# A change to a kernel

A Trainium2 kernel in Tile for eight cores. Each change is traced through the code before it is run; then its result is given, and at the end why.

## The inputs

From the reference program:

~~~python
D_MODEL = 1024
BATCH = 1
SEQ = 256
DEPTH = 1
D_PLE = 256
D_ATTN = D_MODEL // 2
HEAD_DIM = 64
N_ATTN_HEADS = D_ATTN // HEAD_DIM
D_POOL = D_MODEL - D_ATTN
POOL_WINDOWS = (2, 4, 8, 16)
N_POOL_GROUPS = len(POOL_WINDOWS)
POOL_GROUP_DIM = D_POOL // N_POOL_GROUPS
D_MIX = D_ATTN + D_POOL
D_IN_PROJ = 3 * D_ATTN + D_POOL
MOBA_BLOCK = 256
MOBA_TOPK = 3
Q_CHUNK = 64
REL_BUCKETS = 32
REL_MAX_DIST = 128
N_EXPERT_GROUPS = 4
EXPERTS_PER_GROUP = 8
D_EXPERT = 512
TOP_K_INNER = 2
RMS_EPS = 1e-6
kernel_name = "hymba_moba_pool_hiermoe_block"
_drawn_inputs = setup_float32
def setup_float32(seed: int = 0) -> dict:
    key = jax.random.key(0)
    ks = jax.random.split(key, 24)
    f32 = jnp.float32
    nrm = lambda k, shape, s: jax.random.normal(k, shape, f32) * s
    L, G, E = DEPTH, N_EXPERT_GROUPS, EXPERTS_PER_GROUP
    return {
        "x": nrm(ks[0], (BATCH, SEQ, D_MODEL), 1.0),
        "p": nrm(ks[1], (DEPTH, BATCH, SEQ, D_PLE), 1.0),
        "g_mix": 1.0 + nrm(ks[2], (L, D_MODEL), 0.05),
        "w_in": nrm(ks[3], (L, D_MODEL, D_IN_PROJ), D_MODEL ** -0.5),
        "w_pool": nrm(ks[4], (L, N_POOL_GROUPS, POOL_GROUP_DIM, POOL_GROUP_DIM), POOL_GROUP_DIM ** -0.5),
        "pool_scale": 1.0 + nrm(ks[5], (L, D_POOL), 0.1),
        "w_out": nrm(ks[6], (L, D_MIX, D_MODEL), D_MIX ** -0.5),
        "rel_bias": nrm(ks[7], (REL_BUCKETS, N_ATTN_HEADS), 0.5),
        "g_ffn": 1.0 + nrm(ks[8], (L, D_MODEL), 0.05),
        "w_r1": nrm(ks[9], (L, D_MODEL, G), D_MODEL ** -0.5),
        "b_r1": nrm(ks[10], (L, G), 0.01),
        "w_r2": nrm(ks[11], (L, G, D_MODEL, E), D_MODEL ** -0.5),
        "b_r2": nrm(ks[12], (L, G, E), 0.01),
        "w_gate": nrm(ks[13], (L, G, E, D_MODEL, D_EXPERT), D_MODEL ** -0.5),
        "w_up": nrm(ks[14], (L, G, E, D_MODEL, D_EXPERT), D_MODEL ** -0.5),
        "w_down": nrm(ks[15], (L, G, E, D_EXPERT, D_MODEL), D_EXPERT ** -0.5),
        "g_ple": 1.0 + nrm(ks[16], (L, D_MODEL), 0.05),
        "w_ple_proj": nrm(ks[17], (L, D_PLE, D_MODEL), D_PLE ** -0.5),
        "w_ple_gate": nrm(ks[18], (L, D_MODEL, D_MODEL), D_MODEL ** -0.5),
        "g_final": 1.0 + nrm(ks[19], (D_MODEL,), 0.05),
    }
def setup_float32(seed=0):
    import zlib
    import numpy as np
    out = dict(_drawn_inputs(seed))
    spreads = {}
    factors = {'b_r1': 8.0, 'b_r2': 3.13, 'g_ple': 7.163}
    for name, (base, spread) in spreads.items():
        noise = np.random.default_rng([zlib.crc32(name.encode()), seed]).standard_normal(out[name].shape)
        drawn = base * np.exp(spread * noise) if base else spread * noise
        out[name] = __import__('jax').numpy.asarray(drawn.astype(out[name].dtype))
    for name, factor in factors.items():
        out[name] = (out[name] * factor).astype(out[name].dtype)
    return out
def setup_inputs():
    return {k: jnp.asarray(v).astype(jnp.bfloat16) for k, v in setup_float32(0).items()}
~~~

## The kernel

This version passes the check below. Lines that stand in the diff are not repeated here, as marked.

~~~python
from contextlib import ExitStack
import numpy as np
import ml_dtypes
import concourse.bass as bass
import concourse.tile as tile
from concourse import mybir
BF = mybir.dt.bfloat16
F32 = mybir.dt.float32
ALU = mybir.AluOpType
ACT = mybir.ActivationFunctionType
AX = mybir.AxisListType
GROUPS = [list(range(8))]
ALL = ("core_a", "core_b", "hbm")
EPS = 1e-6
NEG = -1e30
CAP = 64
# ... lines 17 to 23 stand in the diff
        "w_gate": (None, None, ALL, None, None),
        "w_up": (None, None, ALL, None, None),
        "w_down": (None, None, ALL, None, None),
    }
def _rel_bucket(n):
    n = np.maximum(n, 0)
    nf = np.maximum(n, 1).astype(np.float32)
    large = 16 + (np.log(nf / np.float32(16)) / np.float32(np.log(8.0)) * 16).astype(np.int32)
# ... lines 32 to 44 stand in the diff
        for to in range(256):
            lo = max(to + 1 - w, 0)
            for ti in range(lo, to + 1):
                band[g, ti // 2, ti % 2, pos(to)] += 1.0 / (to + 1 - lo)
            band[g, to // 2, to % 2, pos(to)] -= 1.0
    p = np.arange(128)
    cb = np.zeros((128, 256), np.float32)
    for b in range(2):
        for a in range(16):
            cb[a::16, 32 * b + 2 * a + b] = 1.0
    cb[:, 64:128] = np.arange(64) - 256
    cb[:, 128:256] = (p[:, None] % 32 == p[None, :] % 32) / 1024.0
    return oh.astype(bf), band.reshape(512, 512).astype(bf), cb.astype(bf)
def kernel(tc, ins, outs):
    nc = tc.nc
    oh_np, band_np, cb_np = _tables()
    oh_d = nc.inline_tensor(oh_np, name="c_onehot")
    band_d = nc.inline_tensor(band_np, name="c_band")
    cb_d = nc.inline_tensor(cb_np, name="c_bf")
    x_d, out_d = ins["x"], outs[0]
    ET = mybir.EngineType
    ET_ALL = [ET.PE, ET.Activation, ET.DVE, ET.SP, ET.Pool]
    with (
        tc.sbuf_pool(name="sb", bufs=1) as sb,
        tc.psum_pool(name="ps", bufs=7) as pp,
        tc.psum_pool(name="ps2", bufs=1) as pp2,
        tc.manual_schedule(engines={ET.PE, ET.Activation, ET.DVE, ET.SP}),
        ExitStack() as es,
    ):
        def T(shape, dt=BF, name=None, tag=None):
            return sb.tile(shape, dt, name=name, tag=tag or name)
        def PS(name, dt=F32):
            n = 512 if dt == F32 else 1024
            return pp.tile([128, n], dt, name=name, tag="ps")
        R1 = T([128, 2, 1024], name="R1")
        H2 = T([128, 2, 1024], name="H2")
# ... lines 81 to 88 stand in the diff
        ident = T([128, 128], name="ident")
# ... lines 90 to 95 stand in the diff
            if len(stream) >= DEPTH:
                tc.add_manual_dep(i.ins, stream[-DEPTH].ins.name, mybir.DependencyInfo(mybir.DependencyClass.Sync, mybir.DependencyReason.DATA))
            stream.append(i)
        grow = T([8, 2, 128], name="grow")
        gp.dma_start(out=grow[:, 0, :], in_=ins["g_mix"][0].rearrange("(k p) -> k p", p=128))
        oh = T([33, 512], name="oh")
        gp.dma_start(out=oh[:], in_=oh_d[:, :])
        xs = T([128, 2, 1024], name="xs")
        xr = x_d[0].rearrange("(p b) d -> p b d", b=2)
        for i in range(4):
            ld(xs[:, :, bass.ts(i, 256)], xr[:, :, bass.ts(i, 256)])
        pid_a = act.partition_id()
        wi = T([128, 8, 4, 64], name="wi")
# ... lines 109 to 129 stand in the diff
            ld(wo[0:64, 0, :], wod[bass.ds(pid_s * 64, 64), :])
# ... lines 131 to 146 stand in the diff
                           ins["w_down"][0, e, 0].rearrange("(f p) d -> p f d", p=128)[:, 2 * h:2 * h + 2, bass.ts(q, 256)])
            for k in range(8):
                for h in range(2):
                    ld(wpg[:, k, bass.ts(h, 512)], ins["w_ple_gate"][0, bass.ts(k, 128), bass.ts(h, 512)])
        relb = T([33, 1], name="relb")
        dve.memset(relb[:], NEG)
        gp.dma_start(out=relb[0:32, :], in_=ins["rel_bias"][:, :])
        gp.dma_start(out=grow[:, 1, :], in_=ins["g_ple"][0].rearrange("(k p) -> k p", p=128))
        cb = T([128, 256], name="cb")
        gp.dma_start(out=cb[:], in_=cb_d[:, :])
        flip = T([128, 128], name="flip")
        gp.affine_select(flip[:], ones[:], pattern=[[1, 128]], compare_op=ALU.is_equal, fill=0.0, base=-127, channel_multiplier=1)
        mhalf = T([128, 2], F32, name="mhalf")
        gp.memset(mhalf[:], -0.5)
        def rsq(out, in_):
            return gp.tensor_tensor(out, in_, mhalf[:, 0:out.shape[-1]], ALU.pow)
        E = [cb[:, 32 * b:32 * b + 32] for b in range(2)]
        iotam = cb[:, 64:128]
        qmat = T([128, 128], F32, name="qmat")
        id8 = T([128, 128], name="id8")
# ... lines 167 to 177 stand in the diff
        for dt in range(8):
# ... lines 179 to 198 stand in the diff
                o = o_ps[h, b] = PS("o_ps")
                mm(o[:], lhsT=id8[:], rhs=xs[:, b, bass.ts(h, 512)], start=True, stop=False)
# ... lines 201 to 218 stand in the diff
        dve.tensor_tensor(kT[:], qk_ps[64:128, 0:256], rsB[64:128, :], ALU.mult)
        vu = T([128, 2, 128], name="vu")
        for b in range(2):
            act.activation(vu[:, b, :], vu_ps[:, 128 * b:128 * b + 128], ACT.Copy, scale=rs1[:, b:b + 1])
        wpl = T([64, 128], name="wpl")
        psc = T([128, 1], name="psc")
        pscf = T([128, 1], F32, name="pscf")
        wr1 = T([128, 8, 4], name="wr1")
        wr2 = T([128, 4, 8, 8], name="wr2")
        gfc = T([128, 8], name="gfc")
        wrg = T([128, 8, 36], F32, name="wrg")
        rbias = T([32, 36], name="rbias")
        g4 = T([4, 2, 256], name="g4")
# ... lines 232 to 238 stand in the diff
            gp.dma_start(out=psc[:], in_=ins["pool_scale"][0].rearrange("(p o) -> p o", o=1), allow_slow_non_contiguous=True)
            gp.tensor_copy(qmat[:], cb[:, 128:256])
            gp.dma_start(out=wr1[:], in_=ins["w_r1"][0].rearrange("(p k) g -> p k g", p=128))
            gp.dma_start(out=wr2[:], in_=ins["w_r2"][0].rearrange("g (p k) e -> p g k e", p=128))
            gp.dma_start(out=gfc[:], in_=ins["g_ffn"][0].rearrange("(p k) -> p k", p=128))
            gp.tensor_copy(pscf[:], psc[:])
            gp.dma_start(out=rbias[:, 0:4], in_=ins["b_r1"][0:1, :].broadcast_to([32, 4]))
            gp.dma_start(out=rbias[:, 4:36], in_=ins["b_r2"][0].rearrange("(o g) e -> o (g e)", o=1).broadcast_to([32, 32]))
            gp.dma_start(out=g4[:, 0, :], in_=ins["g_ffn"][0].rearrange("(j c) -> j c", j=4))
            gp.dma_start(out=g4[:, 1, :], in_=ins["g_final"].rearrange("(j c) -> j c", j=4))
            gp.affine_select(sel[:], ones[0:4, :], pattern=[[1, 128]], compare_op=ALU.is_ge, fill=0.0, base=0, channel_multiplier=-32)
            gp.affine_select(sel[:], sel[:], pattern=[[-1, 128]], compare_op=ALU.is_ge, fill=0.0, base=31, channel_multiplier=32)
            gp.affine_select(ltri[:], ones[:], pattern=[[1, 128]], compare_op=ALU.is_gt, fill=0.0, base=0, channel_multiplier=-1)
# ... lines 252 to 259 stand in the diff
                mm(s_ps[bq][:, 128 * bk:128 * bk + 128], lhsT=qT[:, 128 * bq:128 * bq + 128],
                   rhs=kT[:, 128 * bk:128 * bk + 128], start=True, stop=False)
                mm(s_ps[bq][:, 128 * bk:128 * bk + 128], lhsT=flip[:], rhs=toes[bq][bk], start=False, stop=True)
        pl_ps = PS("pl_ps")
# ... lines 264 to 275 stand in the diff
            pe = T([128, 256], name=f"pe{bq}")
# ... lines 277 to 299 stand in the diff
            mm(a_ps[0:64, 0:256], lhsT=vu[:, bk, 0:64], rhs=PT[:, bk, :], start=bk == 0, stop=bk == 1)
        aT = T([64, 256], name="aT")
        dve.tensor_copy(aT[:], a_ps[0:64, 0:256])
        for h in range(2):
            for b in range(2):
                mm(o_ps[h, b][:], lhsT=aT[:, bass.ts(b, 128)], rhs=wo[0:64, 0, bass.ts(h, 512)], start=False, stop=True)
                eng = act.copy if b == 0 else dve.tensor_copy
                eng(P1[:, b, bass.ts(h, 512)], o_ps[h, b][:])
        for h in range(2):
            n = cc.remote_dma_broadcast_einops(R1[:, :, bass.ts(h, 512)], P1[:, :, bass.ts(h, 512)], remote_sem=sem_r1[h],
                                               rearrange="R (S a) b f -> S (R a) b f", sizes={"a": 16})
            cc.wait_inc(sem_r1[h], n, acquire=[R1[:, :, bass.ts(h, 512)]])
        gp_ps = PS("gp_ps", BF)
        nc.tensor.transpose(gp_ps[:, 0:8], grow[:, 1, :], ident[0:8, 0:8])
        dve.tensor_copy(gcf[:, 8:16], gp_ps[:, 0:8])
        gf_ps = PS("gf_ps")
        mm(gf_ps[:], lhsT=sel[:], rhs=g4[:].rearrange("j a c -> j (a c)"), start=True, stop=True)
        act.copy(gff[:].rearrange("p a c -> p (a c)"), gf_ps[:])
        x1_ps = [PS("x1_ps"), PS("x1_ps")]
        x1 = T([128, 256], F32, name="x1")
        ss2 = T([128, 1], F32, name="ss2")
        x1Tr_ps = PS("x1Tr_ps")
        R1s = R1[:].rearrange("p b (m k) -> p b k m", k=8)
        for h in range(2):
            for j in range(2 * h, 2 * h + 2):
                for b in range(2):
                    mm(x1_ps[h][32 * j:32 * j + 32, 0:256], lhsT=E[b], rhs=R1[:, b, bass.ts(j, 256)], start=b == 0, stop=b == 1)
            hs = slice(64 * h, 64 * h + 64)
            act.activation(junk[hs, 0:256], x1_ps[h][hs, 0:256], ACT.Square, accum_out=ss2[hs, :])
        for k in range(8):
            for b in range(2):
                mm(x1Tr_ps[:, bass.ts(k, 32)], lhsT=R1s[:, b, k, :], rhs=E[b], start=b == 0, stop=b == 1)
        x1Tr = T([128, 8, 32], F32, name="x1Tr")
        dve.tensor_copy(x1Tr[:].rearrange("p k t -> p (k t)"), x1Tr_ps[:, 0:256])
        lg_ps = PS("lg_ps")
        ssq = PS("ssq")
        mm(ssq[:, 0:1], lhsT=qmat[:], rhs=ss2[:], start=True, stop=True)
        for k in range(8):
            mm(lg_ps[0:32, 0:36], lhsT=x1Tr[:, k, :], rhs=wrg[:, k, :], start=k == 0, stop=k == 7)
        x1T_ps = PS("x1T_ps")
# ... lines 340 to 357 stand in the diff
        dve.tensor_reduce(nm1[:], lg[:, 0:4], AX.X, ALU.max, negate=True)
        e1 = T([32, 4], F32, name="e1")
        s1 = T([32, 1], F32, name="s1")
        act.activation(e1[:], lg[:, 0:4], ACT.Exp, bias=nm1[:], accum_out=s1[:])
        ng = T([32, 4], F32, name="ng")
        dve.tensor_scalar(ng[:], lg[:, 0:4], nm1[:], 0.0, ALU.add, ALU.is_lt)
        lm = T([32, 4, 8], F32, name="lm")
        dve.scalar_tensor_tensor(lm[:], ng[:].unsqueeze(2).broadcast_to([32, 4, 8]), NEG, lg[:, 4:36].rearrange("t (g e) -> t g e", g=4), ALU.mult, ALU.add)
        lmf = lm[:].rearrange("t g e -> t (g e)")
        top = T([32, 8], F32, name="top")
        dve.max(top[:], lmf)
        dm = T([32, 32], F32, name="dm")
# ... lines 370 to 375 stand in the diff
        den2 = T([32, 1], F32, name="den2")
        dve.scalar_tensor_tensor(exm[:], lmf, top[:, 1:2], ex[:], ALU.is_ge, ALU.mult, accum_out=den2[:])
        rd2 = T([32, 1], F32, name="rd2")
        dve.reciprocal(rd2[:], den2[:])
        gt = T([32, 8, 4], F32, name="gt")
# ... lines 381 to 389 stand in the diff
        dve.tensor_scalar(mk[:], G[:], 0.0, None, ALU.is_gt)
        pos_ps = PS("pos_ps")
        mkf = mk[:].rearrange("p b e -> p (b e)")
        mm(pos_ps[:, 0:4], lhsT=ltri[:], rhs=mkf[:, 0:4], start=True, stop=True)
        mm(pos_ps[:, 4:8], lhsT=ltri[:], rhs=mkf[:, 4:8], start=True, stop=False)
        mm(pos_ps[:, 4:8], lhsT=ones[:], rhs=mkf[:, 0:4], start=False, stop=True)
        posm = T([128, 8], F32, name="posm")
        dve.scalar_tensor_tensor(posm[:], mkf, -256.0, pos_ps[:, 0:8], ALU.mult, ALU.add)
        mm(pos_ps[:, 8:12], lhsT=ones[:], rhs=mkf[:, 0:4], start=True, stop=False)
        mm(pos_ps[:, 8:12], lhsT=ones[:], rhs=mkf[:, 4:8], start=False, stop=True)
        gh = T([128, 2, 4], F32, name="gh")
        gp.tensor_scalar(gh[:], G[:], 0.5, None, ALU.mult)
        OH = T([128, 8, CAP], name="OH")
        dve.tensor_tensor(OH[:], iotam.unsqueeze(1).broadcast_to([128, 8, CAP]), posm[:].unsqueeze(2).broadcast_to([128, 8, CAP]), ALU.is_equal)
        Pg = T([128, 8, CAP], name="Pg")
        gp.tensor_tensor(Pg[:], OH[:], gh[:].rearrange("p b e -> p (b e)").unsqueeze(2).broadcast_to([128, 8, CAP]), ALU.mult)
        xtra = T([128, 2, 1024], name="xtra", tag="P1")
        gp.memset(xtra[:], 0.0)
        hd = T([128, 8, 256], name="hd")
        cmax = T([128, 1], F32, name="cmax")
        cnt = T([128, 1], mybir.dt.int32, name="cnt")
        dve.tensor_reduce(cmax[:], pos_ps[:, 8:12], AX.X, ALU.max)
        dve.tensor_copy(cnt[:], cmax[:])
        def dispatch(hd, OH):
            OHb = OH[:].rearrange("p (b e) s -> p b (e s)", b=2)
            for st in range(2):
                for k in range(2):
                    d_ps = PS("d_ps")
                    for i in range(4):
                        for b in range(2):
                            mm(d_ps[:, bass.ts(i, 128)], lhsT=H2[:, b, bass.ts(4 * k + i, 128)], rhs=OHb[:, b, bass.ts(st, 128)], start=b == 0, stop=b == 1)
                    eng = act.copy if k == 0 else dve.tensor_copy
                    eng(hd[:, 4 * k:4 * k + 4, bass.ts(st, 128)], d_ps[:].rearrange("p (i s) -> p i s", i=4))
        def expert(e, hd, hid):
            gu = []
            for w in (wg, wu):
                ps_ = PS("gu_ps")
                gu.append(ps_)
                for dt in range(8):
                    for ft in range(4):
                        mm(ps_[:, 64 * ft:64 * ft + 64], lhsT=w[:, e, dt, bass.ts(ft, 128)], rhs=hd[:, dt, bass.ts(e, 64)],
                           start=dt == 0 and ft == 0, stop=dt == 7 and ft == 3)
            th = T([128, 256], F32, name=f"th{e % 2}")
            act.activation(th[:], gu[0][:, 0:256], ACT.Tanh, scale=0.5)
            tg = T([128, 256], F32, name=f"tg{e % 2}")
            dve.scalar_tensor_tensor(tg[:], th[:], 1.0, gu[0][:, 0:256], ALU.add, ALU.mult)
            dve.tensor_tensor(hid[:, e].rearrange("p f s -> p (f s)"), tg[:], gu[1][:, 0:256], ALU.mult)
        def combine_matrix(C, Pg):
            c_ps = PS("c_ps", BF)
            for st in range(2):
                for b in range(2):
                    nc.tensor.transpose(c_ps[:, 256 * st + 128 * b:256 * st + 128 * b + 128],
                                        Pg[:, 4 * b + 2 * st:4 * b + 2 * st + 2, :].rearrange("p e s -> p (e s)"), ident[:])
            act.copy(C[:].rearrange("p s t -> p (s t)"), c_ps[:, 0:512])
        def down(q, hid, ysb):
            y2_ps = PS("y2_ps")
            for st in range(2):
                for ft in range(4):
                    for ei in range(2):
# ... lines 449 to 455 stand in the diff
                for st in range(2):
                    mm(m_ps[:, bass.ts(b, 256)], lhsT=C[:, st, bass.ts(b, 128)], rhs=ysb[:, st, :], start=st == 0, stop=st == 1)
            return m_ps
        dispatch(hd, OH)
        hid = T([128, 4, 4, CAP], name="hid")
        C = T([128, 2, 256], name="C")
        pj = T([128, 256], name="pj")
        for e in range(4):
# ... lines 464 to 474 stand in the diff
            posx = T([128, npass, 4, 2], F32, name="posx", tag="pe0")
            gx = T([128, npass, 4, 2], F32, name="gx", tag="pe1")
            for r in range(npass):
                dve.tensor_scalar(posx[:, r], posm[:].rearrange("p (b e) -> p e b", b=2), float(-CAP * (r + 1)), None, ALU.add)
                dve.tensor_copy(gx[:, r], gh[:].rearrange("p b e -> p e b"))
            wdx = wu[:, 1].rearrange("p a c -> p (a c)").rearrange("p (f d) -> p f d", f=4)
            with tc.For_i(0, npass, 1) as r, tc.For_i(0, 4, 1) as e:
                act.dma_start(out=wg[:, 0], in_=ins["w_gate"][0, bass.ds(e, 1), 0].rearrange("o (k p) f -> p (o k) f", p=128))
                act.dma_start(out=wu[:, 0], in_=ins["w_up"][0, bass.ds(e, 1), 0].rearrange("o (k p) f -> p (o k) f", p=128))
                act.dma_start(out=wdx, in_=ins["w_down"][0, bass.ds(e, 1), 0].rearrange("o (f p) d -> p (o f) d", p=128))
                OHx = T([128, 2, CAP], name="OHx", tag="dg0")
                Pgx = T([128, 2, CAP], name="Pgx", tag="dg1")
                pe_, ge_ = (t[:, bass.ds(r, 1), bass.ds(e, 1), :].rearrange("p o q b -> p (o q b)").unsqueeze(2).broadcast_to([128, 2, CAP]) for t in (posx, gx))
                dve.tensor_tensor(OHx[:], iotam.unsqueeze(1).broadcast_to([128, 2, CAP]), pe_, ALU.is_equal)
                dve.tensor_tensor(Pgx[:], OHx[:], ge_, ALU.mult)
                d_ps = PS("d_ps")
                for dt in range(8):
                    for b in range(2):
                        mm(d_ps[:, bass.ts(dt, CAP)], lhsT=H2[:, b, bass.ts(dt, 128)], rhs=OHx[:, b, :], start=b == 0, stop=b == 1)
                hdx = T([128, 8, CAP], name="hdx", tag="xtra_hd")
                dve.tensor_copy(hdx[:].rearrange("p k s -> p (k s)"), d_ps[:])
                hidx = T([128, 1, 4, CAP], name="hidx", tag="xtra_hid")
                expert(0, hdx, hidx)
                c_ps = PS("c_ps", BF)
                for b in range(2):
# ... lines 500 to 506 stand in the diff
                        mm(y2_ps[0:64, :], lhsT=hidx[:, 0, ft, :], rhs=wdx[:, ft, bass.ts(h, 512)], start=ft == 0, stop=ft == 3)
                    act.copy(ysx[:, bass.ts(h, 512)], y2_ps[0:64, :])
                for h in range(2):
                    for b in range(2):
                        m_ps = PS("m_ps")
                        mm(m_ps[:], lhsT=Cx[:, bass.ts(b, 128)], rhs=ysx[:, bass.ts(h, 512)], start=True, stop=True)
                        dve.tensor_tensor(xtra[:, b, bass.ts(h, 512)], m_ps[:], xtra[:, b, bass.ts(h, 512)], ALU.add)
        x2 = T([128, 256], F32, name="x2")
        ss3 = T([128, 1], F32, name="ss3")
        x2gT = T([128, 8, 32], name="x2gT")
        def post(q):
            R3 = R3s[q]
            sl = slice(32 * q, 32 * q + 32)
            x2_ps = PS("x2_ps")
            for b in range(2):
                mm(x2_ps[sl, 0:256], lhsT=E[b], rhs=R3[:, b, :], start=b == 0, stop=b == 1)
            x2T_ps = PS("x2T_ps")
            for i in range(2):
                for b in range(2):
                    mm(x2T_ps[:, bass.ts(i, 32)], lhsT=R3[:, b, bass.ts(i, 128)], rhs=E[b], start=b == 0, stop=b == 1)
            dve.tensor_tensor(x2[sl, :], x2_ps[sl, 0:256], x1[sl, :], ALU.add)
            act.activation(junk[sl, 0:256], x2[sl, :], ACT.Square, accum_out=ss3[sl, :])
            for i in range(2):
                dt = 2 * q + i
                dve.scalar_tensor_tensor(x2gT[:, dt, :], x2T_ps[:, bass.ts(i, 32)], gcf[:, 8 + dt:9 + dt], x1g[:, dt, :], ALU.mult, ALU.add)
        gl_ps = pp2.tile([128, 512], F32, name="gl_ps", tag="gl")
# ... lines 533 to 559 stand in the diff
        post(3)
        for dt in range(3, 6):
            gl(dt)
        sp = PS("sp")
        mm(sp[:, 0:1], lhsT=qmat[:], rhs=ss3[:], start=True, stop=True)
        t3 = T([128, 1], F32, name="t3")
        dve.tensor_scalar(t3[:], sp[:, 0:1], EPS, 4.0, ALU.add, ALU.mult)
        rs3 = T([128, 1], F32, name="rs3")
        rsq(rs3[:], t3[:])
        for dt in range(6, 8):
            gl(dt)
        x2p = T([128, 256], name="x2p")
        dve.tensor_tensor(x2p[:], x2[:], pj[:], ALU.add)
        th3 = T([128, 256], name="th3")
        act.activation(th3[:], gl_ps[:, 0:256], ACT.Tanh, scale=rs3[:])
        g3 = T([128, 256], name="g3")
        dve.tensor_tensor(g3[:], th3[:], pj[:], ALU.mult)
        x3 = T([128, 256], name="x3")
        dve.tensor_tensor(x3[:], g3[:], x2p[:], ALU.add)
        x3g = T([128, 256], name="x3g")
        dve.tensor_tensor(x3g[:], x3[:], gfin, ALU.mult)
        ss4 = T([128, 1], F32, name="ss4")
        act.activation(junk[:, 0:256], x3[:], ACT.Square, accum_out=ss4[:])
        sp4 = PS("sp4")
        mm(sp4[:, 0:1], lhsT=qmat[:], rhs=ss4[:], start=True, stop=True)
        t4 = T([128, 1], F32, name="t4")
        dve.tensor_scalar(t4[:], sp4[:, 0:1], EPS, None, ALU.add)
        rs4 = T([128, 1], F32, name="rs4")
        rsq(rs4[:], t4[:])
        ob = T([128, 256], name="ob")
        dve.tensor_scalar(ob[:], x3g[:], rs4[:], None, ALU.mult)
        for j in range(4):
            n = cc.remote_dma_broadcast_einops(OA[32 * j:32 * j + 32], ob[32 * j:32 * j + 32, :], remote_sem=sem_oa[j], repeat="R p f -> S p R f")
            cc.wait_inc(sem_oa[j], n, acquire=[OA[32 * j:32 * j + 32]])
        for j in range(4):
            eng = nc.sync if j % 2 == 0 else nc.scalar
            eng.dma_start(out=out_d[0].rearrange("(r t) d -> t r d", t=32)[:, :, bass.ts(j, 256)], in_=OA[32 * j:32 * j + 32, :, :])
~~~

## The check

Each version is built for the chip and then run in the instruction-level simulator with its race detector on. The run must end, and the outputs must be finite and agree with the reference within bounds. A version can fail by a data race, a semaphore race, a deadlock, NaN or inf, wrong values, a read of memory that it has not written, or a refusal by the build. The simulator fills memory that was never written with NaN and refuses most reads of bytes that still belong to an earlier tile. Tile gives a tile its slot at its first write; tiles of one tag take their slots in the order in which the code first writes them, while other ready work may be reordered; a deadlock over slots is found when the kernel is built.

## Change 1, to the kernel above

~~~diff
--- before.py
+++ after.py
@@ -17,7 +17,7 @@
 DEPTH = 6
 def input_shard_spec():
     return {
-        "p": (None, None, ALL, None),
+        "w_ple_proj": (None, None, ALL),
         "w_pool": (None, ("core_a", "core_b"), "hbm", None),
         "pool_scale": (None, ("core_a", "core_b")),
         "rel_bias": (None, ALL),
@@ -32,13 +32,11 @@
     return np.where(n < 16, n, np.minimum(large, 31))
 def _tables():
     bf = ml_dtypes.bfloat16
-    oh = np.zeros((33, 2, 256), np.float32)
-    for k, off in enumerate((0, 1)):
-        dist = 2 * (127 - np.arange(256)) + off
-        bk = _rel_bucket(dist)
-        for i in range(256):
-            oh[bk[i] if dist[i] >= 0 else 32, k, i] = 1.0
-    oh = oh.reshape(33, 512)
+    oh = np.zeros((33, 512), np.float32)
+    dist = 255 - np.arange(512)
+    bk = _rel_bucket(dist)
+    for n in range(512):
+        oh[bk[n] if dist[n] >= 0 else 32, n] = 1.0
     band = np.zeros((4, 128, 2, 256), np.float32)
     pos = lambda tok: (tok % 2) * 128 + tok // 2
     for g, w in enumerate((2, 4, 8, 16)):
@@ -81,8 +79,9 @@
         G = T([128, 2, 4], F32, name="G")
         R3s = [T([128, 2, 256], name=f"R3{q}") for q in range(4)]
         OA = T([128, 8, 256], name="OA")
-        cc = es.enter_context(tc.collective(replica_groups=GROUPS, shared_outs=[t[:] for t in (R1, H2, G, *R3s, OA)], sems=12))
-        sem_r1, sem_h2, sem_g, sem_r3, sem_oa = cc.sems[0:2], cc.sems[2], cc.sems[3], cc.sems[4:8], cc.sems[8:12]
+        PR = T([16, 2, 8, 128], name="PR")
+        cc = es.enter_context(tc.collective(replica_groups=GROUPS, shared_outs=[t[:] for t in (R1, H2, G, *R3s, OA, PR)], sems=13))
+        sem_r1, sem_h2, sem_g, sem_r3, sem_oa, sem_pr = cc.sems[0:2], cc.sems[2], cc.sems[3], cc.sems[4:8], cc.sems[8:12], cc.sems[12]
         mm, act, dve, gp = nc.tensor.matmul, nc.scalar, nc.vector, nc.gpsimd
         ones = T([128, 128], name="ones")
         dve.memset(ones[:], 1.0)
@@ -90,6 +89,15 @@
         gp.affine_select(ident[:], ones[:], pattern=[[1, 128]], compare_op=ALU.is_equal, fill=0.0, base=0, channel_multiplier=-1)
         onesf = T([128, 128], F32, name="onesf")
         gp.memset(onesf[:], 1.0)
+        wz = T([128, 512], name="wz")
+        dve.memset(wz[:], 0.5)
+        warm = T([1, 1], name="warm")
+        act.activation(warm[:], ones[0:1, 0:1], ACT.Exp)
+        def keep_pe_clock(n):
+            f_ps = PS("f_ps")
+            for _ in range(n):
+                mm(f_ps[:], lhsT=ones[:], rhs=wz[:], start=True, stop=True)
+        keep_pe_clock(8)
         stream = []
         def ld(out, in_):
             i = nc.sync.dma_start(out=out, in_=in_)
@@ -109,21 +117,21 @@
         wiv = ins["w_in"][0].rearrange("(k p) (y h c) -> p k y h c", p=128, y=4, h=8)
         for y in range(4):
             act.dma_start(out=wi[:, :, y, :], in_=wiv[:, :, y, bass.ds(pid_a, 1), :].rearrange("p k o c -> p k (o c)"))
+        wg = T([128, 4, 8, 512], name="wg")
+        wu = T([128, 4, 8, 512], name="wu")
+        for dt in range(2):
+            ld(wg[:, 0, dt, :], ins["w_gate"][0, 0, 0, bass.ts(dt, 128), :])
         pid_s = nc.sync.partition_id()
-        warm = T([1, 1], name="warm")
-        act.activation(warm[:], ones[0:1, 0:1], ACT.Exp)
         band = T([128, 2, 256], name="band")
         ld(band[:].rearrange("p b t -> p (b t)"), band_d[bass.ds((pid_s // 2) * 128, 128), :])
         wo = T([128, 2, 1024], name="wo")
         wod = ins["w_out"][0]
         ld(wo[:, 1, 0:512], wod[bass.ds((pid_s // 2) * 128 + 512, 128), 0:512])
         frow = T([1, 512], name="frow")
-        toe0 = T([128, 128], name="toe0")
-        toe1 = T([128, 129], name="toe1")
-        wg = T([128, 4, 8, 512], name="wg")
-        wu = T([128, 4, 8, 512], name="wu")
+        toe = T([128, 258], name="toe")
         wd = T([128, 4, 4, 1024], name="wd")
-        wpp = T([128, 2, 1024], name="wpp")
+        pa = T([128, 2, 256], name="pa")
+        wpc = T([128, 2, 128], name="wpc")
         wpg = T([128, 8, 1024], name="wpg")
         def stream_weights():
             ld(wo[:, 1, 512:1024], wod[bass.ds((pid_s // 2) * 128 + 512, 128), 512:1024])
@@ -131,16 +139,16 @@
             for e in range(4):
                 for w, nm in ((wg, "w_gate"), (wu, "w_up")):
                     for dt in range(8):
-                        if w is wg and e == 0 and dt == 5:
-                            for t, o in ((toe0, 0), (toe1, 256)):
-                                fa = frow[:]
-                                nc.sync.dma_start(out=t[:], in_=bass.AP(fa.tensor, fa.offset + o, [fa.ap[0], [1, 128], [1, t.shape[1]]]))
+                        if w is wg and e == 0 and dt < 2:
+                            continue
+                        if w is wg and e == 0 and dt == 4:
+                            fa = frow[:]
+                            nc.sync.dma_start(out=toe[:], in_=bass.AP(fa.tensor, fa.offset, [fa.ap[0], [2, 128], [1, 258]]))
+                        if w is wu and e == 0 and dt == 0:
+                            ld(pa[:], ins["p"][0, 0].rearrange("(p b) d -> p b d", b=2))
+                            ld(wpc[:], ins["w_ple_proj"][0].rearrange("(p k) c -> p k c", k=2))
                         ld(w[:, e, dt, :], ins[nm][0, e, 0, bass.ts(dt, 128), :])
             for q in range(4):
-                if q == 2:
-                    for k in range(2):
-                        for h in range(2):
-                            ld(wpp[:, k, bass.ts(h, 512)], ins["w_ple_proj"][0, bass.ts(k, 128), bass.ts(h, 512)])
                 for e in range(4):
                     for h in range(2):
                         ld(wd[:, e, 2 * h:2 * h + 2, bass.ts(q, 256)],
@@ -167,11 +175,14 @@
         dve.tensor_scalar(id8[:], ident[:], 0.125, None, ALU.mult)
         ss1 = T([128, 2, 2], F32, name="ss1")
         junk = T([128, 512], name="junk")
+        junk2 = T([128, 512], name="junk2")
         hT = T([128, 8, 256], name="hT")
         gcf = T([128, 16], F32, name="gcf")
         rs1 = T([128, 2], F32, name="rs1")
         tmp1 = T([128, 2], F32, name="tmp1")
         rsd = T([128, 2, 128], F32, name="rsd")
+        for b in range(2):
+            dve.scalar_tensor_tensor(junk2[:], xs[:, b, 0:512], 1.0 / 1024, xs[:, b, 0:512], ALU.mult, ALU.mult, accum_out=ss1[:, b, 0:1])
         gt_ps = PS("gt_ps", BF)
         nc.tensor.transpose(gt_ps[:, 0:8], grow[:, 0, :], ident[0:8, 0:8])
         dve.tensor_copy(gcf[:, 0:8], gt_ps[:, 0:8])
@@ -179,20 +190,28 @@
             tp = PS("tp", BF)
             for b in range(2):
                 nc.tensor.transpose(tp[:, 128 * b:128 * b + 128], xs[:, b, bass.ts(dt, 128)], ident[:])
-            if dt % 4 == 3:
-                h = dt // 4
+            if dt == 3:
+                fps = PS("fps")
+                mm(fps[0:1, :], lhsT=relb[:], rhs=oh[:], start=True, stop=True)
+                act.copy(frow[:], fps[0:1, :])
+            if dt == 7:
                 for b in range(2):
-                    act.activation(junk[:], xs[:, b, bass.ts(h, 512)], ACT.Square, scale=1.0 / 32, accum_out=ss1[:, b, h:h + 1])
-            if dt == 7:
+                    act.activation(junk[:], xs[:, b, 512:1024], ACT.Square, scale=1.0 / 32, accum_out=ss1[:, b, 1:2])
+            if dt in (1, 3):
                 act.activation(hT[:, dt, :], tp[:, 0:256], ACT.Copy, scale=gcf[:, dt:dt + 1])
             else:
                 dve.tensor_scalar(hT[:, dt, :], tp[:, 0:256], gcf[:, dt:dt + 1], None, ALU.mult)
         dve.scalar_tensor_tensor(tmp1[:], ss1[:, :, 0], EPS, ss1[:, :, 1], ALU.add, ALU.add)
         pow1 = rsq(rs1[:], tmp1[:])
-        fps = PS("fps")
-        mm(fps[0:1, :], lhsT=relb[:], rhs=oh[:], start=True, stop=True)
-        act.copy(frow[:], fps[0:1, :])
         stream_weights()
+        qk_ps = PS("qk_ps")
+        for dt in range(8):
+            mm(qk_ps[:, 0:256], lhsT=wi[:, dt, 0:2, :].rearrange("p y c -> p (y c)"), rhs=hT[:, dt, :], start=dt == 0, stop=dt == 7)
+        vu_ps = PS("vu_ps")
+        for b in range(2):
+            for dt in range(8):
+                mm(vu_ps[:, 128 * b:128 * b + 128], lhsT=hT[:, dt, 128 * b:128 * b + 128],
+                   rhs=wi[:, dt, 2:4, :].rearrange("p y c -> p (y c)"), start=dt == 0, stop=dt == 7)
         o_ps = {}
         for h in range(2):
             for b in range(2):
@@ -201,18 +220,9 @@
         rsB_ps = PS("rsB_ps")
         for b in range(2):
             dve.tensor_scalar(rsd[:, b, :], ident[:], rs1[:, b:b + 1], None, ALU.mult)
-        qk_ps = PS("qk_ps")
-        for dt in range(8):
-            mm(qk_ps[:, 0:256], lhsT=wi[:, dt, 0:2, :].rearrange("p y c -> p (y c)"), rhs=hT[:, dt, :], start=dt == 0, stop=dt == 7)
-        for b in range(2):
             mm(rsB_ps[:, 128 * b:128 * b + 128], lhsT=onesf[:], rhs=rsd[:, b, :], start=True, stop=True)
         rsB = T([128, 256], F32, name="rsB")
         act.copy(rsB[:], rsB_ps[:, 0:256])
-        vu_ps = PS("vu_ps")
-        for b in range(2):
-            for dt in range(8):
-                mm(vu_ps[:, 128 * b:128 * b + 128], lhsT=hT[:, dt, 128 * b:128 * b + 128],
-                   rhs=wi[:, dt, 2:4, :].rearrange("p y c -> p (y c)"), start=dt == 0, stop=dt == 7)
         qT = T([64, 256], name="qT")
         kT = T([64, 256], name="kT")
         dve.scalar_tensor_tensor(qT[:], qk_ps[0:64, 0:256], 0.125, rsB[0:64, :], ALU.mult, ALU.mult)
@@ -232,7 +242,6 @@
         sel = T([4, 128], name="sel")
         gff = T([128, 2, 256], name="gff")
         gfr, gfin = gff[:, 0, :], gff[:, 1, :]
-        pown = T([32, 256], name="pown")
         ltri = T([128, 128], name="ltri")
         with tc.issue_after(pow1.ins):
             gp.dma_start(out=wpl[:], in_=ins["w_pool"][0, 0])
@@ -252,8 +261,8 @@
             gp.tensor_tensor(wrg[:, :, 0:4], wr1[:], gfc[:].unsqueeze(2).broadcast_to([128, 8, 4]), ALU.mult)
             for g in range(4):
                 gp.tensor_tensor(wrg[:, :, 4 + 8 * g:12 + 8 * g], wr2[:, g], gfc[:].unsqueeze(2).broadcast_to([128, 8, 8]), ALU.mult)
-            gp.dma_start(out=pown[:], in_=ins["p"][0, 0])
-        toes = ((toe0[:], toe1[:, 1:129]), (toe1[:, 0:128], toe0[:]))
+        toev = toe[:].rearrange("p (j two) -> p two j", two=2)
+        toes = ((toev[:, 1, 0:128], toev[:, 0, 1:129]), (toev[:, 0, 0:128], toev[:, 1, 0:128]))
         s_ps = [PS("s_ps"), PS("s_ps")]
         for bq in range(2):
             for bk in range(2):
@@ -264,12 +273,9 @@
         for b in range(2):
             mm(pl_ps[0:64, 0:256], lhsT=vu[:, b, 64:128], rhs=band[:, b, :], start=b == 0, stop=b == 1)
         plT = T([64, 256], name="plT")
-        act.copy(plT[:], pl_ps[0:64, 0:256])
         y_ps = PS("y_ps")
-        mm(y_ps[:, 0:256], lhsT=wpl[:], rhs=plT[:], start=True, stop=True)
         PT = T([128, 2, 256], name="PT")
         yT = T([128, 256], name="yT")
-        pes, dgs = [], []
         for bq in range(2):
             nmax = T([128, 1], F32, name=f"nmax{bq}")
             dve.tensor_reduce(nmax[:], s_ps[bq][:, 0:256], AX.X, ALU.max, negate=True)
@@ -277,23 +283,22 @@
             den = T([128, 1], F32, name=f"den{bq}")
             act.activation(pe[:], s_ps[bq][:, 0:256], ACT.Exp, bias=nmax[:], accum_out=den[:])
             if bq == 0:
-                act.activation(yT[:], y_ps[:, 0:256], ACT.Copy, scale=pscf[:, 0:1])
-            pes.append((pe, den))
-        for bq in range(2):
+                act.copy(plT[:], pl_ps[0:64, 0:256])
             rden = T([128, 1], F32, name=f"rden{bq}")
-            dve.reciprocal(rden[:], pes[bq][1][:])
+            dve.reciprocal(rden[:], den[:])
             dg = T([128, 128], name=f"dg{bq}")
             dve.tensor_scalar(dg[:], ident[:], rden[:], None, ALU.mult)
-            dgs.append(dg)
-        for h in range(2):
-            for b in range(2):
-                mm(o_ps[h, b][:], lhsT=yT[:, bass.ts(b, 128)], rhs=wo[:, 1, bass.ts(h, 512)], start=False, stop=False)
-        for bq in range(2):
             ptp = PS("ptp")
             for bk in range(2):
-                mm(ptp[:, 128 * bk:128 * bk + 128], lhsT=pes[bq][0][:, 128 * bk:128 * bk + 128], rhs=dgs[bq][:], start=True, stop=True)
-            eng = act.copy if bq == 0 else dve.tensor_copy
-            eng(PT[:, :, 128 * bq:128 * bq + 128], ptp[:, 0:256].rearrange("p (k q) -> p k q", k=2))
+                mm(ptp[:, 128 * bk:128 * bk + 128], lhsT=pe[:, 128 * bk:128 * bk + 128], rhs=dg[:], start=True, stop=True)
+            if bq == 0:
+                mm(y_ps[:, 0:256], lhsT=wpl[:], rhs=plT[:], start=True, stop=True)
+            else:
+                act.activation(yT[:], y_ps[:, 0:256], ACT.Copy, scale=pscf[:, 0:1])
+            dve.tensor_copy(PT[:, :, 128 * bq:128 * bq + 128], ptp[:, 0:256].rearrange("p (k q) -> p k q", k=2))
+        for h in range(2):
+            for b in range(2):
+                mm(o_ps[h, b][:], lhsT=yT[:, bass.ts(b, 128)], rhs=wo[:, 1, bass.ts(h, 512)], start=False, stop=False)
         P1 = T([128, 2, 1024], name="P1")
         a_ps = PS("a_ps")
         for bk in range(2):
@@ -340,18 +345,19 @@
         for dt in range(8):
             for b in range(2):
                 mm(x1T_ps[:, bass.ts(dt, 32)], lhsT=R1[:, b, bass.ts(dt, 128)], rhs=E[b], start=b == 0, stop=b == 1)
+        pT_ps = PS("pT_ps", BF)
+        pav = pa[:].rearrange("p b (d k) -> p b k d", k=2)
+        for b in range(2):
+            for k in range(2):
+                nc.tensor.transpose(pT_ps[:, bass.ts(2 * b + k, 128)], pav[:, b, k, :], ident[:])
+        pT = T([128, 4, 128], name="pT")
+        act.copy(pT[:].rearrange("p a t -> p (a t)"), pT_ps[:, 0:512])
+        keep_pe_clock(5)
         t2 = T([128, 1], F32, name="t2")
         dve.tensor_scalar(t2[:], ssq[:, 0:1], EPS, None, ALU.add)
         rs2 = T([128, 1], F32, name="rs2")
         rsq(rs2[:], t2[:])
         x1b = T([128, 256], name="x1b")
-        for h in range(2):
-            hs = slice(64 * h, 64 * h + 64)
-            dve.scalar_tensor_tensor(x1b[hs, :], x1_ps[h][hs, 0:256], rs2[hs, :], gff[hs, 0, :], ALU.mult, ALU.mult)
-            for j in range(2 * h, 2 * h + 2):
-                n = cc.remote_dma_broadcast_einops(H2[:, :, bass.ts(j, 256)], x1b[32 * j:32 * j + 32, :], remote_sem=sem_h2,
-                                                   repeat="R (a b) f -> S (R a) b f", sizes={"a": 16, "b": 2})
-        cc.wait_inc(sem_h2, 4 * n, acquire=[H2[:]])
         lg = T([32, 36], F32, name="lg")
         dve.scalar_tensor_tensor(lg[:], lg_ps[0:32, 0:36], rs2[0:32, :], rbias[:], ALU.mult, ALU.add)
         nm1 = T([32, 1], F32, name="nm1")
@@ -359,6 +365,12 @@
         e1 = T([32, 4], F32, name="e1")
         s1 = T([32, 1], F32, name="s1")
         act.activation(e1[:], lg[:, 0:4], ACT.Exp, bias=nm1[:], accum_out=s1[:])
+        pj_ps = PS("pj_ps")
+        PJ = T([128, 2, 128], name="PJ")
+        for b in range(2):
+            for k in range(2):
+                mm(pj_ps[:, bass.ts(b, 128)], lhsT=pT[:, 2 * b + k, :], rhs=wpc[:, k, :], start=k == 0, stop=k == 1)
+        keep_pe_clock(6)
         ng = T([32, 4], F32, name="ng")
         dve.tensor_scalar(ng[:], lg[:, 0:4], nm1[:], 0.0, ALU.add, ALU.is_lt)
         lm = T([32, 4, 8], F32, name="lm")
@@ -370,6 +382,13 @@
         dve.tensor_scalar(dm[:], lmf, top[:, 0:1], None, ALU.subtract)
         ex = T([32, 32], F32, name="ex")
         act.activation(ex[:], dm[:], ACT.Exp)
+        for h in range(2):
+            hs = slice(64 * h, 64 * h + 64)
+            dve.scalar_tensor_tensor(x1b[hs, :], x1_ps[h][hs, 0:256], rs2[hs, :], gff[hs, 0, :], ALU.mult, ALU.mult)
+            for j in range(2 * h, 2 * h + 2):
+                n = cc.remote_dma_broadcast_einops(H2[:, :, bass.ts(j, 256)], x1b[32 * j:32 * j + 32, :], remote_sem=sem_h2,
+                                                   repeat="R (a b) f -> S (R a) b f", sizes={"a": 16, "b": 2})
+        cc.wait_inc(sem_h2, 4 * n, acquire=[H2[:]])
         r1 = T([32, 1], F32, name="r1")
         dve.reciprocal(r1[:], s1[:])
         exm = T([32, 32], F32, name="exm")
@@ -381,9 +400,12 @@
         dve.tensor_scalar(gt[:].rearrange("t e g -> t g e"), exm[:].rearrange("t (g e) -> t g e", g=4), rd2[:], r1[:], ALU.mult, ALU.mult)
         n = cc.remote_dma_broadcast_einops(G[:], gt[:], remote_sem=sem_g, rearrange="R (a b) S g -> S (R a) b g", sizes={"a": 16, "b": 2})
         cc.wait_inc(sem_g, n, acquire=[G[:]])
+        act.mul(PJ[:].rearrange("p b c -> p (b c)"), pj_ps[:, 0:256], 0.5)
         for h in range(2):
             hs = slice(64 * h, 64 * h + 64)
             act.copy(x1[hs, :], x1_ps[h][hs, 0:256])
+        n = cc.remote_dma_broadcast_einops(PR[:], PJ[:], remote_sem=sem_pr, rearrange="R (S a) b f -> S a b R f", sizes={"a": 16})
+        cc.wait_inc(sem_pr, n, acquire=[PR[:]])
         x1g = T([128, 8, 32], F32, name="x1g")
         dve.tensor_tensor(x1g[:], x1T_ps[:, 0:256].rearrange("p (k t) -> p k t", k=8), gcf[:, 8:16].unsqueeze(2).broadcast_to([128, 8, 32]), ALU.mult)
         mk = T([128, 2, 4], name="mk")
@@ -449,7 +471,7 @@
                         e = 2 * st + ei
                         mm(y2_ps[64 * ei:64 * ei + 64, bass.ts(st, 256)], lhsT=hid[:, e, ft, :],
                            rhs=wd[:, e, ft, bass.ts(q, 256)], start=ft == 0, stop=ft == 3)
-            act.copy(ysb[:].rearrange("p s c -> p (s c)"), y2_ps[:])
+            act.copy(ysb.rearrange("p s c -> p (s c)"), y2_ps[:])
         def to_tokens(C, ysb):
             m_ps = PS("m_ps")
             for b in range(2):
@@ -464,11 +486,6 @@
             expert(e, hd, hid)
             if e == 0:
                 combine_matrix(C, Pg)
-                pT_ps = PS("pT_ps", BF)
-                for k in range(2):
-                    nc.tensor.transpose(pT_ps[:, 32 * k:32 * k + 32], pown[:, bass.ts(k, 128)], ident[0:32, 0:32])
-                pT = T([128, 2, 32], name="pT")
-                dve.tensor_copy(pT[:].rearrange("p k t -> p (k t)"), pT_ps[:, 0:64])
         big = nc.values_load(cnt[0:1, 0:1], engines=ET_ALL, min_val=0, max_val=256)
         npass = 256 // CAP - 1
         with tc.If(big > CAP):
@@ -500,7 +517,7 @@
                     nc.tensor.transpose(c_ps[0:64, bass.ts(b, 128)], Pgx[:, b, :], ident[:])
                 Cx = T([64, 256], name="Cx", tag="xtra_c")
                 act.copy(Cx[:], c_ps[0:64, 0:256])
-                ysx = T([64, 1024], name="ysx", tag="ysb3")
+                ysx = T([64, 1024], name="ysx", tag="hT")
                 for h in range(2):
                     y2_ps = PS("y2_ps")
                     for ft in range(4):
@@ -533,27 +550,31 @@
         def gl(dt):
             for j in range(4):
                 mm(gl_ps[32 * j:32 * j + 32, 0:256], lhsT=x2gT[:, dt, :], rhs=wpg[:, dt, bass.ts(j, 256)], start=dt == 0, stop=dt == 7)
+        ysb = T([128, 4, 2, 256], name="ysb", tag="wi")
+        P3s = T([128, 4, 2, 256], name="P3s", tag="xs")
         def y2(q):
-            ysb = T([128, 2, 256], name=f"ysb{q}")
-            down(q, hid, ysb)
-            return ysb
+            down(q, hid, ysb[:, q])
+            return ysb[:, q]
         def combine(q, ysb):
             m_ps = to_tokens(C, ysb)
-            P3 = T([128, 2, 256], name=f"P3{q}")
-            dve.tensor_tensor(P3[:], m_ps[:].rearrange("p (b c) -> p b c", b=2), xtra[:, :, bass.ts(q, 256)], ALU.add)
-            n = cc.remote_dma_broadcast_einops(R3s[q][:], P3[:], remote_sem=sem_r3[q], rearrange="R (S a) b f -> S (R a) b f", sizes={"a": 16})
+            P3 = P3s[:, q]
+            dve.tensor_tensor(P3, m_ps[:].rearrange("p (b c) -> p b c", b=2), xtra[:, :, bass.ts(q, 256)], ALU.add)
+            n = cc.remote_dma_broadcast_einops(R3s[q][:], P3, remote_sem=sem_r3[q], rearrange="R (S a) b f -> S (R a) b f", sizes={"a": 16})
             cc.wait_inc(sem_r3[q], n, acquire=[R3s[q][:]])
-        combine(0, y2(0))
-        combine(1, y2(1))
+        ys = [y2(0), y2(1)]
+        combine(0, ys[0])
+        ys.append(y2(2))
+        combine(1, ys[1])
         post(0)
-        combine(2, y2(2))
-        post(1)
         pj_ps = PS("pj_ps")
         for j in range(4):
-            for k in range(2):
-                mm(pj_ps[32 * j:32 * j + 32, 0:256], lhsT=pT[:, k, :], rhs=wpp[:, k, bass.ts(j, 256)], start=k == 0, stop=k == 1)
-        act.mul(pj[:], pj_ps[:, 0:256], 0.5)
-        combine(3, y2(3))
+            for b in range(2):
+                mm(pj_ps[32 * j:32 * j + 32, 0:256], lhsT=E[b][0:16, :], rhs=PR[:, b, 2 * j:2 * j + 2, :].rearrange("a r f -> a (r f)"), start=b == 0, stop=b == 1)
+        ys.append(y2(3))
+        act.copy(pj[:], pj_ps[:, 0:256])
+        combine(2, ys[2])
+        post(1)
+        combine(3, ys[3])
         post(2)
         for dt in range(3):
             gl(dt)
~~~

### Trace

1. The hunks in order, facts only.
- Spec: `p` becomes whole on each core; `w_ple_proj` is split on its last axis, 128 columns a core.
- `_tables`: `oh` is built directly as [33, 512] with `dist = 255 - n`.
- Collective: `PR` [16,2,8,128] is added and `sems=13`.
- Prelude: `wz`, an earlier `warm`, and `keep_pe_clock(8)` writing a PSUM tile `f_ps`.
- Loads: two `wg` pieces move up; `toe` [128,258] replaces `toe0/toe1`; `pa` and `wpc` replace `wpp` and `pown`.
- Norm: `junk2`, with half the squares on DVE; `fps` moves to dt == 3; `qk_ps` and `vu_ps` move ahead of `o_ps`.
- Attention: one merged `bq` loop.
- Router: `pT_ps`, `pj_ps`, two more `f_ps`, the H2 send moved later, a PR exchange.
- Tail: `ysb`, `P3s` and `ysx` on tags `wi`, `xs` and `hT`; reordered `y2`, `combine`, `post`.

2. Bias table. `toe[p,i] = frow[2p+i]`, from the pattern `[2,128],[1,258]`; the highest index is 254+257 = 511, inside `frow`. The source stays in one partition and repeats only on the read side. Old `toe0[p,j]` had distance 254-2p-2j; `toev[:,1,0:128]` reads frow[2p+2j+1], distance 254-2p-2j. Old `toe1[:,1:129]` had 253-2p-2j; `toev[:,0,1:129]` reads frow[2p+2j+2], the same. Old `toe1[:,0:128]` had 255-2p-2j; `toev[:,0,0:128]` gives that. Four of four agree.

3. Is `frow` written before the `toe` DMA reads it? `fps` at dt == 3 reads `relb` and `oh`, both written earlier in the code; `act.copy(frow[:], ...)` follows, and `stream_weights()` is called after the loop. The SP queue waits for `frow`, while `frow` needs `xs` pieces that SP issued before. No cycle arises.

4. Weight stream. The `continue` skips wg e=0 for dt 0 and 1, exactly the pieces loaded early; dt=4 emits `toe` and then still loads its piece. `pa` and `wpc` load at wu e=0 dt=0, before their readers in code order.

5. Norm sums. DVE forms x·(1/1024)·x over columns 0:512 into `ss1[:, b, 0:1]`; ACT squares x/32 over 512:1024 into `ss1[:, b, 1:2]`. All four cells of `tmp1`'s inputs are written, and the accumulator is F32. Both DVE inputs start at partition 0.

6. PSUM slots at the start, seven available. `f_ps`, `gt_ps`, tp0 to tp3, `fps` fill seven. tp4 takes f_ps's slot, whose only accessors are earlier matmuls; tp5 can have gt_ps's after the `gcf` copy, and tp6 and tp7 follow the `hT` copies. Then qk, vu, four o_ps and rsB are seven live. rsB is freed by `act.copy(rsB[:]...)`, qk by the `qT`/`kT` operations, vu by the two ACT scalings. `s_ps[0]`, `s_ps[1]` and `pl_ps` fit those three, with four o_ps held open.

7. Does `y_ps` create a slot cycle, being requested before `ptp`? Its first write comes after ptp0's matmuls, so the order is pl, ptp0, y, ptp1. ptp0 can have s_ps[0]'s slot after Exp 0. y can have pl's after `plT`, which it reads anyway. ptp1 can have s_ps[1]'s after Exp 1, or ptp0's after the PT copy.
ACT order is Exp0, plT, Exp1, yT; PE order is ptp0, y, ptp1; DVE order is dg0, PT0, dg1, PT1. Every wait points backward. `a_ps` comes after the yT matmuls, hence after y_ps is read.

8. Router slots: gp, gf, x1a, x1b, x1Tr, ssq, lg are seven. x1T may follow gp's copy, pT follows gf's, f_ps follows x1Tr's, and lg's matmuls already need that copy. Live then: x1a, x1b, ssq, lg, x1T, pT, f. `pj_ps` needs one of f (PE only), pT (ACT copy issued earlier) or ssq (`t2`); none depends on later PE work. The second f_ps likewise; `pos_ps` comes after the `lg` read. The wait closes on those earlier readers.

9. Transposes. `pT_ps` is BF [128,1024] with four 128-column outputs, even and contiguous, so the pairing rule that the Trainium skill's PSUM page gives for 2-byte transposes puts each element at its own address. Input d index is 2d+k; `wpc` holds row 2p+k. Contraction over p and k covers all 256 rows. `PJ[p,b,c]` is token 2p+b, column 128R+c.

10. PR exchange. Source "R (S a) b f" has 8·16 = 128 partitions; destination a b R f is 16×2×8×128, the shape of `PR`. Eight sources each fill one R slice, so every byte is written. Does anything share its semaphore? `cc.sems[12]` is the thirteenth, while `sem_oa` ends at 11. The acquire names all of `PR`; no other code writes it.

11. The reader: `lhsT=E[b][0:16, :]`, row a having its one at column 2a+b; `rhs=PR[:, b, 2j:2j+2, :]` gives 16×256. Both start at partition 0. The output at partition 32j holds token 2a+b of this core and columns 256j onward, the layout of `x2`. The 0.5 is applied once, in `act.mul(PJ...)`, and the later operation is a plain copy. Each j is another quadrant and its b=0,1 pair runs whole, so no start flag clears an open sum.

12. Moving the H2 send: `x1b` still needs `rs2`, `gff` and `x1_ps`, all available; `act.copy(x1...)` still follows. `sem_h2` still counts four sends. G depends on DVE results that do not need H2, and PR is sent after G on every core, so the cores agree on the order.

13. Reused tags. `xs` and `wi` hold 2048 bf16 elements, as do `P3s` and `ysb` (4·2·256); `ysx` has 1024 in `hT`'s 2048. Last reads: xs in the o_ps identity matmuls, wi and hT in qk/vu. All precede the new writes, and Tile's release orders them. The four `ysb[:, q]` and `P3s[:, q]` slices are disjoint, so sending one while writing another is no conflict. `ysb.rearrange` is now called on an AP, and `to_tokens` slices it as [128,2,256].

14. Tail order. y2 0, y2 1, m0, y2 2, m1, x2, x2T, pj, y2 3: each has an ACT or DVE reader issued before it is needed. `post(0)` waits for R3s[0], sent by every core in `combine(0)` before its own `post(0)`; `post(1)` and `post(2)` likewise follow their sends. `pj` is copied before `x2p` reads it.

15. Space: new PR 4096, wz 1024, pa 1024, junk2 1024 and some 512-byte tiles against wpp 4096, the four ysb (one enlarged by ysx) and the four P3; usage falls. The body of `down` is partly left out, but its visible operands fit.

16. Forecast: no fault found. The riskiest new access is the read of `PR` by the pj matmuls after remote writes; `cc.wait_inc(sem_pr, n, acquire=[PR[:]])` closes it. The residual risk is a builder rule about the never-read `f_ps` or the 16-partition destination.

Verdict before the run: it passes the check (chance of passing: 87 in 100).

### Result

The version passed the check.

## Why change 1 passed

A near version read memory that it had not written, or went out of bounds:

~~~text
concourse.bass_interp.WorkerFailure: Worker process crashed during simulation: 1 (exit code 1), 2 (exit code 1), 3 (exit code 1), 4 (exit code 1), 5 (exit code 1), 6 (exit code 1), 7 (exit code 1), 8 (exit code 1)
Worker 1 raised RuntimeError: Attempt to read data for sbuf tensor pT_567 (id: 82) accessed memory that's uninitialized
(The other workers' errors are in this exception's `raised`, and on stderr.)
~~~

From that version to this one:

~~~diff
--- before.py
+++ after.py
@@ -352,11 +352,6 @@
                 nc.tensor.transpose(pT_ps[:, bass.ts(2 * b + k, 128)], pav[:, b, k, :], ident[:])
         pT = T([128, 4, 128], name="pT")
-        pj_ps = PS("pj_ps")
-        PJ = T([128, 2, 128], name="PJ")
+        act.copy(pT[:].rearrange("p a t -> p (a t)"), pT_ps[:, 0:512])
         keep_pe_clock(5)
-        for b in range(2):
-            for k in range(2):
-                mm(pj_ps[:, bass.ts(b, 128)], lhsT=pT[:, 2 * b + k, :], rhs=wpc[:, k, :], start=k == 0, stop=k == 1)
-        keep_pe_clock(6)
         t2 = T([128, 1], F32, name="t2")
         dve.tensor_scalar(t2[:], ssq[:, 0:1], EPS, None, ALU.add)
@@ -371,4 +366,10 @@
         s1 = T([32, 1], F32, name="s1")
         act.activation(e1[:], lg[:, 0:4], ACT.Exp, bias=nm1[:], accum_out=s1[:])
+        pj_ps = PS("pj_ps")
+        PJ = T([128, 2, 128], name="PJ")
+        for b in range(2):
+            for k in range(2):
+                mm(pj_ps[:, bass.ts(b, 128)], lhsT=pT[:, 2 * b + k, :], rhs=wpc[:, k, :], start=k == 0, stop=k == 1)
+        keep_pe_clock(6)
         ng = T([32, 4], F32, name="ng")
         dve.tensor_scalar(ng[:], lg[:, 0:4], nm1[:], 0.0, ALU.add, ALU.is_lt)
@@ -400,5 +401,4 @@
         n = cc.remote_dma_broadcast_einops(G[:], gt[:], remote_sem=sem_g, rearrange="R (a b) S g -> S (R a) b g", sizes={"a": 16, "b": 2})
         cc.wait_inc(sem_g, n, acquire=[G[:]])
-        act.copy(pT[:].rearrange("p a t -> p (a t)"), pT_ps[:, 0:512])
         act.mul(PJ[:].rearrange("p b c -> p (b c)"), pj_ps[:, 0:256], 0.5)
         for h in range(2):
~~~

The place where the near version broke was `pT`, the SBUF tile between the PE transposes and the new projection matmuls. In the passing version `act.copy(pT[:].rearrange("p a t -> p (a t)"), pT_ps[:, 0:512])` stands directly after `pT = T([128, 4, 128], name="pT")` and before the matmuls with `lhsT=pT[:, 2 * b + k, :]`. It writes all 4·128 columns those four matmuls read.

In the near version those matmuls came first, and the only copy into `pT` stood after the G exchange, just before `act.mul(PJ...)`. Tile derives dependencies from accesses in the order the code makes them, so a read with no earlier write gets nothing to wait for; the later copy becomes a write after a read. The message names `pT_567` as uninitialized in worker 1 and lists all eight workers as crashed, which fits. The rule comes from the code's order and the message.

The rest of the new chain holds: the PR exchange pushes eight sources into eight R slices, and `acquire=[PR[:]]` makes the `pj` matmuls' read of `PR` wait for the count, though `wait_inc` itself executes nothing.

The trace in hindsight. The forecast was right. One remark in step 15 is false: the body of `down` is not partly left out, since the lines that the listing skips stand in the diff. Step 15's list also omits the growth of `pT` from 128 to 1024 bytes a partition, but usage still falls. Step 8 came nearest to the deciding line with "pT (ACT copy issued earlier)", but used it only for PSUM slots; step 9 checked the transposes and column pairing without asking who writes `pT` before the matmuls. Step 16 named `PR` as the riskiest access; the near run shows `pT` was a real one. Recounted and standing: frow index 254+257 = 511, thirteen semaphores (2+1+1+4+4+1), 2048 elements for `P3s` and `ysb`. The result settles the doubts about the never-read `f_ps` and the 16-partition destination for build and simulator; chip behaviour was not run. Step 13's last reads can be checked in full, because every line that the listing skips is printed in the diff.

To carry over. When a change moves a producer copy or its consumer matmuls for a staging tile, find in code order the write that covers every byte the consumer reads; a copy placed later gives that read nothing to wait for.
